# A change to a kernel

A Trainium2 kernel in Tile. Each change is traced through the code before it is run; then its result is given, and at the end why.

## The inputs

From the reference program:

~~~python
D_MODEL = 1024
BATCH = 1
SEQ = 256
DEPTH = 2
N_MIXERS = 2
S5_GROUP = 16
S5_GROUPS = D_MODEL // S5_GROUP
S5_STATE = 64
HEAD_DIM = 64
N_HEADS = D_MODEL // HEAD_DIM
D_ATTN = N_HEADS * HEAD_DIM
DILATED_PAIRS = ((128, 1), (512, 4), (2048, 16))
N_DIL_GROUPS = len(DILATED_PAIRS)
ATTN_BLOCK = 128
N_BUCKETS = 32
MAX_DISTANCE = 2048
D_FF = ((8 * D_MODEL // 3 + 127) // 128) * 128
N_EXPERTS = 8
TOP_K = 2
D_FF_EXPERT = 7 * D_MODEL // 2
N_S5_LAYERS = (DEPTH + 1) // 2
N_ATTN_LAYERS = DEPTH // 2
DEEPNORM_ALPHA = (2 * DEPTH) ** 0.25
DEEPNORM_BETA = (8 * DEPTH) ** -0.25
LN_EPS = 1e-5
NEG_INF = -1e30
kernel_name = 'hybrid_s5_dilated_attn_moe_deepnorm'
~~~

The reference program's inputs, by name, type and shape:

~~~text
x: float32 [1, 256, 1024]
s5_w_in: float32 [1, 1024, 1024]
s5_a_re: float32 [1, 64, 64]
s5_a_im: float32 [1, 64, 64]
s5_log_dt: float32 [1, 64]
s5_b_re: float32 [1, 64, 64, 16]
s5_b_im: float32 [1, 64, 64, 16]
s5_c_re: float32 [1, 64, 16, 64]
s5_c_im: float32 [1, 64, 16, 64]
s5_d: float32 [1, 1024]
s5_w_glu: float32 [1, 1024, 2048]
attn_w_qkv: float32 [1, 1024, 9216]
attn_w_o: float32 [1, 1024, 1024]
rel_bias: float32 [32, 16]
ffn_w1: float32 [1, 1024, 2816]
ffn_w3: float32 [1, 1024, 2816]
ffn_w2: float32 [1, 2816, 1024]
moe_w_router: float32 [1, 1024, 8]
moe_w1: float32 [1, 8, 1024, 3584]
moe_w3: float32 [1, 8, 1024, 3584]
moe_w2: float32 [1, 8, 3584, 1024]
ln_g: float32 [2, 2, 1024]
ln_b: float32 [2, 2, 1024]
~~~

## The kernel

This version passes the check below. Parts that the changes do not touch are left out, as marked.

~~~python
import math
from contextlib import ExitStack
import numpy as np
import concourse.bass as bass
import concourse.tile as tile
from concourse import mybir
from concourse._compat import with_exitstack
F32 = mybir.dt.float32
F32R = mybir.dt.float32r
I32 = mybir.dt.int32
U32 = mybir.dt.uint32
ACTF = mybir.ActivationFunctionType
ALU = mybir.AluOpType
AX = mybir.AxisListType
PSUM = bass.MemoryType.PSUM
DRAM = bass.MemoryType.DRAM
D, S, G, P, C, H = 1024, 256, 64, 64, 16, 16
FF, FE, E = 2816, 3584, 8
NFP = FF // 256
NJ = FE // 512
ALPHA = 4.0 ** 0.25
EPS = 1e-5
NEG = -1e30
MAGIC = 12582912.0
NVEC = 9
# ... lines 26 to 33 stand in the diff
    def __init__(self, nc, seq, raw, pairs):
        self.nc, self.seq = nc, seq
        self.free, self.pairs = list(raw), list(pairs)
        self.loaded, self.ready = {}, {}
        self.nload = self.nsplit = self.cur = 0
        self.last, self.gone = [], []
        self.load()
    def cuts(self, i, tail):
        if i == 0:
            return [lambda q, c=c: q[:, 1024 * c:1024 * c + 1024] for c in range(2)]
        if i < len(self.seq) - tail:
            return [lambda q: q]
        return [lambda q, c=c: q.rearrange("p (f c) -> p f c", c=1024)[:, :, 512 * c:512 * c + 512] for c in range(2)]
    def load(self):
        while self.free and self.nload < len(self.seq):
# ... lines 49 to 53 left out
            t = self.free.pop(0)
# ... lines 55 to 58 left out
    def add(self, raw=(), pairs=()):
        self.free.extend(raw)
        self.pairs.extend(pairs)
        self.load()
    def split(self, upto, eng=None):
        while self.nsplit in self.loaded and self.nsplit <= upto:
            i = self.nsplit
            _, n, s = self.seq[i]
            if s:
                if not self.pairs:
                    return
                t = self.loaded.pop(i)
                pair = self.pairs.pop(0)
                hi, lo = pair
                for cut in self.cuts(i, 6):
                    t_, h_, l_ = (cut(q[:, 0:n]) for q in (t, hi, lo))
                    self.nc.scalar.copy(out=h_, in_=t_)
                    (eng or self.nc.vector).tensor_tensor(out=l_, in0=t_, in1=h_, op=ALU.subtract)
                self.ready[i] = pair
                self.back(t)
            else:
                self.ready[i] = self.loaded.pop(i)
            self.nsplit += 1
            self.load()
    def retire(self, buf):
        self.gone.append(buf)
        self.free, self.pairs = ([p for p in q if p is not buf] for q in (self.free, self.pairs))
    def back(self, buf):
        if not any(buf is g for g in self.gone):
            (self.pairs if isinstance(buf, tuple) else self.free).append(buf)
    def release(self):
        for p in self.last:
            self.back(p)
        self.last = []
        self.load()
    def take(self):
        self.split(self.cur)
        self.cur += 1
        return self.ready.pop(self.cur - 1)
    def get(self, ahead=9, hold=False, eng=None):
        if not hold:
            self.release()
        self.split(self.cur + ahead, eng)
        p = self.ready.pop(self.cur)
        self.last.append(p)
        self.cur += 1
        return p
@with_exitstack
def trunk(ctx: ExitStack, tc: tile.TileContext, a, out, dbg=None):
    nc = tc.nc
    ctx.enter_context(tc.manual_schedule())
    V, A, T, Q = nc.vector, nc.scalar, nc.tensor, nc.gpsimd
# ... lines 111 to 113 left out
    def pool(name, bufs=1, **k):
        return tc.tile_pool(name=name, bufs=bufs, reuse_waits="tile", **k)
# ... lines 116 to 118 left out
    dram = ctx.enter_context(tc.tile_pool(name="dram", bufs=1, space=DRAM))
    raw = [ring.tile([128, 2048], F32, name=f"raw{i}") for i in range(4)]
    pairs = []
    seq = []
    for i in range(4):
        seq.append((a["w_in"][i], 2048, False))
    for i in range(8):
        seq.append((a["w_glu"][i], 2048, True))
    for i in range(3 * NFP):
        seq.append((a["ffn"][i], 2048, True))
# ... lines 129 to 132 left out
    for i in range(4):
        seq.append((a["w_o"][i], 2048, True))
# ... lines 135 to 141 left out
    moe_seq = []
    for n in range(E * NJ + 1):
        for m, qs in ((n, range(4)), (n - 1, (4, 5))):
            if 0 <= m < E * NJ:
                moe_seq += [(piece(m // NJ, 6 * (m % NJ) + q), 2048, False) for q in qs]
    idn = const.tile([128, 160], F32, name="idn")
    ident, ident4 = idn[:, 0:128], idn[:, 128:160]
    uni = const.tile([128, 256], F32, name="uni")
    lnT = const.tile([128, 4, 2, 8], F32, name="lnT")
    ones, iota = uni[:, 0:128], uni[:, 128:256]
    xT = [act.tile([128, 8, S], F32R, name=f"xT{i}") for i in range(2)]
    s5 = ExitStack()
    sp = s5.enter_context(pool("s5", side="right"))
    pm = s5.enter_context(pool("s5m", side="right"))
    prep = ExitStack()
# ... lines 157 to 162 left out
    A.dma_start(out=x0T[:, 0:4, :], in_=a["xT"][:, 0:4, :])
    A.dma_start(out=x0T[:, 4:8, :], in_=a["xT"][:, 4:8, :])
    A.dma_start(out=bb, in_=a["s5b"])
    A.dma_start(out=idn, in_=a["ident"])
    A.dma_start(out=cc, in_=a["s5c"])
    ws = Stream(nc, seq + moe_seq, raw, pairs)
    A.dma_start(out=uni, in_=a["uni"][:, 0:256])
    A.dma_start(out=lnT, in_=a["lnT"])
# ... lines 171 to 183 left out
        V.scalar_tensor_tensor(out=o, in0=in0, scalar=s, in1=in1, op0=op0, op1=op1)
        return o
    def tt(in0, in1, op, o=None):
        o = tmp() if o is None else o
        V.tensor_tensor(out=o, in0=in0, in1=in1, op=op)
        return o
    M_, A_, S_ = ALU.mult, ALU.add, ALU.subtract
    done = {}
    def expo(z, key):
# ... lines 193 to 196 left out
        n = ts(t, MAGIC + 127.0, S_)
# ... lines 198 to 208 left out
        V.tensor_scalar(out=e, in0=t.bitcast(I32), scalar1=23, scalar2=None, op0=ALU.logical_shift_left)
        yield
        done[key] = stt(p, 1.0, e.bitcast(F32), A_, M_, o=p)
    def sincos(th, key):
        t = ts(th, 2.0 / math.pi, M_, MAGIC, A_)
        yield
        n = ts(t, MAGIC, S_)
# ... lines 216 to 222 left out
        r2 = tt(r, r, M_)
# ... lines 224 to 226 left out
        s = tt(s, r2, M_, o=s)
# ... lines 228 to 230 left out
        s = tt(s, r2, M_, o=s)
        yield
        s = tt(s, r, M_, o=s)
        yield
        s = tt(s, r, A_, o=s)
# ... lines 236 to 238 left out
        c = tt(c, r2, M_, o=c)
# ... lines 240 to 242 left out
        c = tt(c, r2, M_, o=c)
# ... lines 244 to 250 left out
        k = ts(k, MAGIC, S_, o=k)
# ... lines 252 to 281 left out
        V.reciprocal(out=den, in_=den)
# ... lines 283 to 316 left out
        tt(c, c, M_, o=c2)
        stt(s_, 2.0, c, M_, M_, o=sc)
        q = tt(s_, s_, M_, o=sqt)
        yield
        tt(c2, q, S_, o=c2)
# ... lines 322 to 341 left out
    def big(ap):
# ... lines 343 to 360 left out
    tt(mag, mag, M_, o=r2t)
# ... lines 362 to 366 left out
    py = ps.enter_context(pool("ps_y", bufs=2, space=PSUM))
# ... lines 368 to 383 left out
        A.copy(out=uT[:, m:m + 2], in_=pu)
# ... lines 385 to 392 left out
    def place(u, dst, sign=1.0):
        for h in range(2):
            pp = slice(64 * h, 64 * h + 64)
            A.mul(out=dst[pp, ..., C * h:C * h + C], in_=sets[u][0][pp], mul=sign)
    for h in range(2):
        pp = slice(64 * h, 64 * h + 64)
        cs_ = slice(C * h, C * h + C)
        A.copy(out=cpad[pp, 0, :, cs_], in_=cc[pp, 0])
        A.mul(out=cpad[pp, 1, :, cs_], in_=cc[pp, 1], mul=-1.0)
# ... lines 402 to 415 left out
        tt(e, r2t, M_, o=o)
# ... lines 417 to 450 left out
        A.copy(out=rtab[m % 2][:, :, 1:64], in_=r2t[:, 4 * m:4 * m + 4, None].to_broadcast([128, 4, 63]))
# ... lines 452 to 496 left out
    def s5_out(m, p):
# ... lines 498 to 500 left out
        for i in range(4):
            for eo in (1, 0):
                for jj in range(4):
                    r = p[:, i, jj].rearrange("p c t -> p (c t)")
                    q = slice(32 * jj, 32 * jj + 32)
                    T.matmul(y[q, 1, :] if eo else y[q, 0, 1:128], lhsT=cpad[:, 2 - 2 * eo + i // 2, 4 * m + jj, :],
                             rhs=r if eo else r[:, 0:127], start=False, stop=True, tile_position=(0, 32 * jj),
                             skip_group_check=True)
# ... lines 509 to 512 left out
        A.copy(out=gT[0][:, m, :], in_=gt)
# ... lines 514 to 529 left out
        A.mul(out=dd[:, m, :], in_=ident, mul=prm[:, 96 + m:97 + m])
# ... lines 531 to 537 left out
    pairs.extend(tuple(ringp.tile([128, 2048], F32R, name=f"sp{i}_{h}") for h in range(2)) for i in range(2))
    ws.add(pairs=pairs)
# ... lines 540 to 547 left out
        T.matmul(pb_, lhsT=o[:, 384:384 + H], rhs=o[:, 0:384], start=True, stop=True)
        A.copy(out=vs, in_=pb_)
        A.dma_start(out=vecs[:, 3 * i:3 * i + 3, :], in_=vs.rearrange("p (a b) -> p a b", b=128))
# ... lines 551 to 553 left out
    def glu(n, vg, hf, pp, tag):
# ... lines 555 to 558 left out
        for t in range(2):
            for k in range(4):
                kk = 4 * hf + k
                x_ = [g_[:, kk, t * 128:t * 128 + 128] for g_ in gT]
# ... lines 563 to 589 left out
    x1 = [xx[:, D * i:D * i + D] for i in range(2)]
# ... lines 591 to 599 left out
    pairs.append(tuple(ring2.tile([128, 2048], F32R, name=f"sp2_{h}") for h in range(2)))
# ... lines 601 to 603 left out
    ws.add(pairs=pairs[2:] + [pair4])
    lst = work.tile([128, 2, 2, 6], F32, name="lst", bufs=1)
# ... lines 606 to 612 left out
    def residual_steps(t, n, src):
        xs = x1[t][:, n * 512:n * 512 + 512]
        return [lambda: V.scalar_tensor_tensor(out=xs, in0=xs, scalar=ALPHA, in1=src, op0=M_, op1=A_),
                lambda: V.bn_stats(out=lst[:, t, n, :], in_=xs)]
    def ln_power(t):
        mv, q = lmv[:, t, :], lr_[:, t]
        V.bn_aggr(out=mv, in_=lst[:, t])
        V.tensor_scalar(out=q[:, 0:1], in0=mv[:, 1:2], scalar1=EPS, scalar2=None, op0=A_)
        Q.tensor_tensor(out=q[:, 1:2], in0=q[:, 0:1], in1=mhalf, op=ALU.pow)
# ... lines 622 to 624 left out
        V.scalar_tensor_tensor(out=w_, in0=y, scalar=v, in1=y, op0=M_, op1=M_)
        V.tensor_scalar(out=w_, in0=w_, scalar1=-0.5, scalar2=1.5, op0=M_, op1=A_)
        V.tensor_tensor(out=y, in0=y, in1=w_, op=M_)
    def ln_scale(t):
        ln_root(t)
        for n in range(2):
            xs = x1[t][:, n * 512:n * 512 + 512]
# ... lines 632 to 640 left out
    def turned(i, t, tr, lnw=None, plain=None):
        cs = slice(t * 128, t * 128 + 128)
        f_ = lnw.tile([128, 8, 128], F32, tag="lnf", name="lnf") if plain is None else plain[:, :, cs]
        for j in range(5):
            if j < 4:
                g_, b_ = ([lnT[:, i, q, k:k + 1] for k in (j, 4 + j)] for q in range(2))
# ... lines 647 to 668 left out
        A.activation(out=sg, in_=glu_o[n, 1][t], func=ACTF.Sigmoid)
# ... lines 670 to 679 left out
    A.copy(out=sv[0], in_=glu_o[1, 0][0])
    V.tensor_copy(out=sv[1], in_=glu_o[1, 0][1])
# ... lines 682 to 684 left out
    for t in range(2):
        for kk in range(8):
            x_ = [g_[:, kk, t * 128:t * 128 + 128] for g_ in gT]
# ... lines 688 to 694 left out
    last = [None, None, g1[0], None, g1[1], None, g1[2], lambda: ln_power(1), lambda: ln_scale(1)]
# ... lines 696 to 703 left out
    def gated_in(ab):
        sl = fw.tile([128, 2, 256], F32, tag="sl", name="sl")
        A.activation(out=sl, in_=ab[0], func=ACTF.Silu)
        V.tensor_tensor(out=sl, in0=sl, in1=ab[1], op=M_)
        return sl
    def hidden(fp, sl):
        hh = fw.tile([128, 2, 256], F32R, tag="hh", name="hh")
        hl = fw.tile([128, 2, 256], F32R, tag="hl", name="hl")
        A.copy(out=hh, in_=sl)
        V.tensor_tensor(out=hl, in0=sl, in1=hh, op=S_)
# ... lines 714 to 737 left out
    for i, b in enumerate(btab):
        hs = slice(4 * i, 4 * i + 4)
        for cl in range(2):
            pp = slice(64 * cl, 64 * cl + 64)
# ... lines 742 to 754 left out
    for fp in range(1, NFP):
        ab = []
        for i in range(2):
# ... lines 758 to 765 left out
            if fp == 1 and i == 0:
                p_ = ptn.tile([128, 2, 256], F32, tag="tr", name="h0")
                for t in range(2):
                    for f in range(2):
                        T.transpose(p_[:, f, t * 128:t * 128 + 128], h0[:, t, f * 128:f * 128 + 128], ident)
                hidden(0, p_)
        if fp == 1:
            trs.close()
            pacc = accs.enter_context(pool("ps_f", space=PSUM, side="right"))
            acc = [[pacc.tile([128, 512], F32, name=f"facc{t}{n}") for n in range(2)] for t in range(2)]
        hidden(fp, gated_in(ab))
        if fp < NFP - 1:
            w = [q.rearrange("p (f c) -> p f c", c=1024) for q in ws.get()]
# ... lines 779 to 782 left out
    w2 = [[q.rearrange("p (f c) -> p f c", c=1024) for q in ws.get(9, hold=i == 1, eng=Q)] for i in range(2)]
# ... lines 784 to 788 left out
    ln_power(0)
# ... lines 790 to 793 left out
    pvs_ = ExitStack()
    pv = pvs_.enter_context(pool("ps_v", bufs=1, space=PSUM))
    trs = ExitStack()
    ptn = trs.enter_context(pool("ps_n1", bufs=2, space=PSUM))
    lnw = trs.enter_context(pool("lnw1", bufs=1, side="right"))
    ws.retire(pair4)
    ov = [pv.tile([128, 512], F32, tag=f"v{t}", name=f"pv{t}")[:, 0:384] for t in range(2)]
    w = [[q[:, 0:1536].rearrange("p (k c) -> p k c", c=384) for q in ws.get(1 - hf, hold=hf == 1)] for hf in range(2)]
    def values(t, kk, w):
        x_ = [q[:, kk, t * 128:t * 128 + 128] for q in xT]
        for ip, (s_, m_) in enumerate(passes(x_, [q[:, kk % 4, :] for q in w])):
            T.matmul(ov[t], lhsT=s_, rhs=m_, start=(kk == 0 and ip == 0), stop=(kk == 7 and ip == 2))
    for t in range(2):
        weave(turned(1, t, flips(t, ptn), lnw),
              [] if t else after(residual_steps(1, 1, acc[1][1])))
        ws.split(ws.cur + 9 * t, V if t else Q)
        for kk in korder:
            values(t, kk, w[kk // 4])
# ... lines 812 to 815 left out
    for t in range(2):
        dump(f"x2_{t}", x1[t])
    gbs.close()
    xps.close()
    ring4 = ctx.enter_context(pool("ring4", side="right"))
    ws.add([ring4.tile([128, 2048], F32, name=f"raw{i}") for i in range(8, 11)])
    oTs = ExitStack()
    oTp = oTs.enter_context(pool("oT", side="right"))
    oT = [oTp.tile([128, 8, 256], F32R, name=f"oT{i}") for i in range(2)]
    with ExitStack() as e:
        ats, scs = ExitStack(), ExitStack()
        ap_ = ats.enter_context(pool("attn", side="right"))
        aw = ats.enter_context(pool("attnw", bufs=2, side="right"))
        pqk = e.enter_context(pool("ps_qk", bufs=2, space=PSUM))
        psc = scs.enter_context(pool("ps_sc", bufs=2, space=PSUM))
        ptr = scs.enter_context(pool("ps_tr", bufs=1, space=PSUM))
        po = scs.enter_context(pool("ps_o", bufs=1, space=PSUM))
        qT, kT = ([[None] + [ap_.tile([128, 256], F32, name=f"{n}T{i}{g}") for g in (1, 2)] for i in range(2)] for n in "qk")
        qq, kk_ = (ap_.tile([128, 2, 256], F32R, name=n) for n in ("qq", "kk"))
        ql = ap_.tile([128, 256], F32R, name="ql")
        def undilated(o):
            hs = [slice(64 * h2, 64 * h2 + 64) for h2 in range(2)]
            for h2 in range(2):
                A.mul(out=qq[hs[h2], h2, :], in_=o[hs[h2], 0, :], mul=0.125)
            for h2 in range(2):
                A.copy(out=kk_[hs[h2], h2, :], in_=o[hs[h2], 1, :])
            for h2 in range(2):
                V.scalar_tensor_tensor(out=ql[hs[h2], :], in0=o[hs[h2], 0, :], scalar=0.125, in1=qq[hs[h2], h2, :],
                                       op0=M_, op1=S_)
                V.tensor_tensor(out=kk_[hs[1 - h2], h2, :], in0=o[hs[h2], 1, :], in1=kk_[hs[h2], h2, :], op=S_)
                Q.tensor_copy(out=qq[hs[1 - h2], h2, :], in_=qq[hs[h2], h2, :])
        vt = [[ap_.tile([128, 384], F32, name=f"v{i}{t}") for t in range(2)] for i in range(2)]
        def attn_steps(hp):
# ... lines 849 to 851 left out
            def scores(h2, t):
                s = psc.tile([128, 3, 128], F32, tag="sc", name="sc")
                hs = slice(64 * h2, 64 * h2 + 64)
                T.matmul(s[:, 0:3 - t:2 - t, :], lhsT=qq[:, h2, t * 128:t * 128 + 128], rhs=kk_[:, h2, :],
                         start=True, stop=False)
                T.matmul(s[:, 0:3 - t:2 - t, :], lhsT=ql[hs, t * 128:t * 128 + 128], rhs=kk_[hs, h2, :],
                         start=False, stop=True, tile_position=(64 * h2, 0))
                for g in (1, 2):
                    for cl in range(2):
                        c0 = 64 * ((g - 1) ^ cl)
                        cs = slice(t * 128 + 64 * cl, t * 128 + 64 * cl + 64)
                        T.matmul(s[64 * cl:64 * cl + 64, 1 + t, c0:c0 + 64], lhsT=qT[par][g][hs, cs], rhs=kT[par][g][hs, cs],
                                 start=True, stop=True, tile_position=(64 * h2, 64 * cl))
                h = 2 * hp + h2
                lg = aw.tile([128, 384], F32, tag="lg", name="lg", bufs=2)
                m = aw.tile([128, 4], F32, tag="mx", name="mx", bufs=4)
# ... lines 868 to 875 left out
            def flip(h2, t):
# ... lines 877 to 879 left out
                for i in range(3):
                    at = (0, 2, 1)[i] if t == 0 else i
                    T.transpose(p_[:, at, :], pr[h2, t][:, i * 128:i * 128 + 128], ident)
                A.copy(out=pT[h2][:, :, t, :], in_=p_)
            def pvs():
                o = po.tile([128, 256], F32, tag="o", name="o")
                def mm(h2, c0, c1, lhsT, rhs, start, stop):
                    T.matmul(o[64 * h2:64 * h2 + 64, c0:c1], lhsT=lhsT[:, 64 * h2:64 * h2 + 64], rhs=rhs, start=start,
                             stop=stop, tile_position=(0, 64 * h2), skip_group_check=True)
# ... lines 889 to 897 left out
                A.copy(out=oT[0][:, hp, :], in_=o)
                V.tensor_tensor(out=oT[1][:, hp, :], in0=o, in1=oT[0][:, hp, :], op=S_)
# ... lines 900 to 902 left out
            st_ = [at.get(i) for i in range(27)]
# ... lines 904 to 910 left out
        for hp in range(8):
            par = hp % 2
            for g in gorder(hp):
                w = [q.rearrange("p (k c) -> p k c", c=256) for q in ws.get()]
                o = pqk.tile([128, 2, 256], F32, tag="qk", name="qkp")
                for qk in range(2):
                    for k in range(8):
                        w_ = [q[:, k, qk * 128:qk * 128 + 128] for q in w]
                        for ip, (s_, m_) in enumerate(passes(w_, [q[:, k, :] for q in xT])):
                            T.matmul(o[:, qk, :], lhsT=s_, rhs=m_, start=(k == 0 and ip == 0), stop=(k == 7 and ip == 2))
# ... lines 921 to 924 left out
                else:
                    A.mul(out=qT[par][g], in_=o[:, 0, :], mul=0.125)
                    V.tensor_copy(out=kT[par][g], in_=o[:, 1, :])
            if hp:
                ov = [pv.tile([128, 512], F32, tag=f"v{t}", name=f"pv{t}")[:, 0:384] for t in range(2)]
                for hf in range(2):
                    w = [q[:, 0:1536].rearrange("p (k c) -> p k c", c=384) for q in ws.get()]
# ... lines 932 to 937 left out
            if hp in (2, 4, 6):
                ws.add(bts[hp // 2 - 1:hp // 2])
            for t, f in ((0, A.copy), (1, V.tensor_copy)):
# ... lines 941 to 949 left out
        def out_proj(t, n, kk, w):
            x_ = [q[:, kk, t * 128:t * 128 + 128] for q in oT]
            for ip, (s_, m_) in enumerate(passes(x_, [q[:, kk % 4, :] for q in w])):
                T.matmul(wo[n][t], lhsT=s_, rhs=m_, start=(kk == 0 and ip == 0), stop=(kk == 7 and ip == 2))
        for n in range(2):
            w = [q.rearrange("p (k c) -> p k c", c=512) for q in ws.get()]
            for kk in range(4):
                for t in range(2):
                    out_proj(t, n, kk, w)
                    next(prev, None)
        w = [[q.rearrange("p (k c) -> p k c", c=512) for q in ws.get(9, hold=n == 1)] for n in range(2)]
        for kk in range(4, 7):
            for n in range(2):
                out_proj(0, n, kk, w[n])
# ... lines 964 to 968 left out
        ws.add(bts[3:])
        for n in range(2):
            out_proj(0, n, 7, w[n])
        for n in range(2):
            for kk in range(4, 8):
                out_proj(1, n, kk, w[n])
        oTs.close()
        mo = ctx.enter_context(pool("moe", side="right"))
        ring5 = ctx.enter_context(pool("ring5", side="right"))
        rws = ExitStack()
        rw = rws.enter_context(pool("rt", side="right"))
        x3T = rw.tile([128, 8, 256], F32, name="x3T")
        wr = rw.tile([128, 8, 32], F32, name="wr")
        uni2 = rw.tile([128, 136], F32, name="uni2")
        upper, pick = uni2[:, 0:128], uni2[:, 128:136]
        for t_, s_ in ((wr, a["w_router"]), (uni2, a["uni"][:, 256:392])):
            Q.dma_start(out=t_, in_=s_)
        ws.release()
# ... lines 987 to 993 stand in the diff
        r1 = residual_steps(1, 0, wo[0][1])
        r1[0]()
        ln_scale(0)
        r1[1]()
        ptn = e.enter_context(pool("ps_n2", bufs=2, space=PSUM))
        pr_ = e.enter_context(pool("ps_r", space=PSUM))
        by_e, by_i = (mo.tile([128, 8, 8], F32, name=f"by_{q}") for q in "ei")
        mask, rank, gate = (by_e[:, 2 * q:2 * q + 2] for q in range(3))
        cst = mo.tile([128, 32], F32, name="cst")
        Q.dma_start(out=cst, in_=a["uni"][:, 392:424])
# ... lines 1004 to 1018 stand in the diff
            V.tensor_tensor(out=ex, in0=ex, in1=dn, op=M_)
            V.tensor_tensor(out=o1, in0=o1, in1=dn[:, :, None].to_broadcast([128, 2, 8]), op=M_)
            V.tensor_tensor(out=o2, in0=o2, in1=ex[:, :, None].to_broadcast([128, 2, 8]), op=M_)
            V.tensor_tensor(out=gate, in0=o1, in1=o2, op=A_)
        def counts(pp):
            o = pp.tile([128, 8], F32, tag="tt", name="cn")
            for t in range(2):
                T.matmul(o, lhsT=ones, rhs=mask[:, t, :], start=(t == 0), stop=(t == 1))
            V.tensor_copy(out=by_e[:, 6, :], in_=o)
            V.tensor_copy(out=by_e[:, 7, :], in_=cst[:, 0:8])
            V.scalar_tensor_tensor(out=key, in0=o, scalar=8.0, in1=cst[:, 8:16], op0=M_, op1=A_)
            V.tensor_tensor(out=cube[:, 0, 0:7, 0:7], in0=key[:, None, 1:8].to_broadcast([128, 7, 7]),
                            in1=key[:, 1:8, None].to_broadcast([128, 7, 7]), op=ALU.is_gt)
            V.tensor_copy(out=place, in_=cst[:, 16:24])
            V.tensor_reduce(out=place[:, 1:8], in_=cube[:, 0, 0:7, 0:7], axis=AX.X, op=A_)
        def order():
            V.tensor_tensor(out=by_i, in0=place[:, None, :].to_broadcast([128, 8, 8]),
                            in1=cst[:, 16:24][:, :, None].to_broadcast([128, 8, 8]), op=ALU.is_equal)
            V.tensor_tensor(out=cube, in0=by_e[:, :, None, :].to_broadcast([128, 8, 8, 8]),
                            in1=by_i[:, None, :, :].to_broadcast([128, 8, 8, 8]), op=M_)
            V.tensor_reduce(out=by_i, in_=cube, axis=AX.X, op=A_)
            V.tensor_copy(out=cint[:, 0:8], in_=by_i[0:1, 7, :])
            V.tensor_tensor(out=key, in0=by_i[:, 6, :], in1=cst[:, 24:32], op=S_)
            V.tensor_reduce(out=place[:, 0:1], in_=key, axis=AX.X, op=ALU.max)
            V.tensor_scalar(out=place[:, 0:1], in0=place[:, 0:1], scalar1=0.0, scalar2=None, op0=ALU.max)
            V.tensor_copy(out=cint[:, 8:9], in_=place[0:1, 0:1])
            first.extend([0] + [nc.values_load(cint[0:1, i:i + 1], engines=[mybir.EngineType.SP], min_val=0,
                                               max_val=(E - 1) * PIECES) for i in range(1, E)])
            ws.load()
        xh = [q.rearrange("p (t k) c -> p t (k c)", t=2) for q in xT]
# ... lines 1049 to 1055 left out
        def rows(t, hf, pp, tag):
            o = pp.tile([128, 4, 128], F32, tag=tag, name="xb")
            for k in range(4):
                T.transpose(o[:, k, :], x3T[:, 4 * hf + k, t * 128:t * 128 + 128], ident)
            xbs[t, hf] = o.rearrange("p a b -> p (a b)")
        def parts(t, hf):
            c = slice(512 * hf, 512 * hf + 512)
            A.copy(out=xh[0][:, t, c], in_=xbs[t, hf])
            V.tensor_tensor(out=xh[1][:, t, c], in0=xbs[t, hf], in1=xh[0][:, t, c], op=S_)
        def logits(t):
            cs = slice(t * 128, t * 128 + 128)
            for kk in range(2):
                for q in range(4):
                    T.matmul(lgq[32 * q:32 * q + 32, cs], lhsT=wr[:, 4 * kk + q, :], rhs=x3T[:, 4 * kk + q, cs],
                             start=(kk == 0), stop=(kk == 1), tile_position=(0, 32 * q))
            V.tensor_copy(out=lgs[:, cs], in_=lgq[:, cs])
            T.matmul(lgp[:, t, :], lhsT=lgs[:, cs], rhs=pick, start=True, stop=True)
# ... lines 1073 to 1076 left out
        weave(turned(2, 0, flips(0, ptn), None, x3T),
              [None, r[0], None, r[1], lambda: ln_power(1), lambda: logits(0), lambda: rows(0, 0, pqk, "qk"),
               lambda: ln_scale(1), lambda: best(0), lambda: rows(0, 1, pqk, "qk")])
        tr = flips(1, ptn)
        ws.add([xx])
        ws.retire(xx)
# ... lines 1083 to 1087 left out
        V.tensor_tensor(out=o1, in0=nrv, in1=idx[:, :, 0:1].to_broadcast([128, 2, 8]), op=ALU.is_equal)
        V.tensor_tensor(out=o2, in0=nrv, in1=idx[:, :, 1:2].to_broadcast([128, 2, 8]), op=ALU.is_equal)
        V.tensor_tensor(out=mask, in0=o1, in1=o2, op=A_)
        parts(0, 1)
        T.matmul(rk.rearrange("p a b -> p (a b)"), lhsT=upper, rhs=mask.rearrange("p a b -> p (a b)"),
                 start=True, stop=True)
        T.matmul(rk[:, 1, :], lhsT=ones, rhs=mask[:, 0, :], start=False, stop=True, skip_group_check=True)
        rows(1, 1, ptn, "tr")
        V.tensor_tensor(out=ex, in0=top[:, :, 1], in1=top[:, :, 0], op=S_)
        A.activation(out=ex, in_=ex, func=ACTF.Exp)
        V.tensor_copy(out=rank, in_=rk)
        one_hots(0, by_e)
        parts(1, 0)
        parts(1, 1)
    rws.close()
    pvs_.close()
    mw = ctx.enter_context(pool("moew"))
# ... lines 1105 to 1157 stand in the diff
                lo, m, oc = ((0, 64, 0), (64, 32, 256))[b]
                for hf in range(2):
# ... lines 1160 to 1171 stand in the diff
                A.copy(out=h_[:, 0:q], in_=p_[:, 0:q])
            def down(n, b):
                ee, j = divmod(n, NJ)
                h_ = hTs[n % 2]
                if b == 0:
                    got[n, 2] = [ws.take() for _ in range(2)]
                    if j == 0:
                        yp[ee] = [pyy.tile([128, 512 // (i + 1)], F32, tag=f"y{i}", name=f"y{i}") for i in range(2)]
                for hf in range(2):
                    w = got[n, 2][hf].rearrange("p (f c) -> p f c", c=1024)
                    for f in range(2):
# ... lines 1183 to 1233 stand in the diff
            for f in gather(0):
# ... lines 1235 to 1248 stand in the diff
                        gated(n, i)
                if n < NS:
                    up(n, 0, 0)
                    if not big:
                        gated(n, 0)
                if 0 < n < NS:
                    flip(n - 1)
                for _ in range(4 if n == 0 else 2):
                    aside()
                if n < NS:
                    up(n, 1, 0)
                    if not big:
                        gated(n, 1)
                if n == NS - 1:
                    if big:
                        rest()
                    if not spare:
                        nc.sync.dma_start(out=ws.free[0], in_=gain_bias(3))
                        spare.extend(ws.free.pop(0).rearrange("p (a b) -> p a b", a=2) for _ in range(2))
                if n > 0:
                    down(n - 1, 0)
                    if n == NS - 1:
                        flip(n)
                    if bigp:
# ... lines 1273 to 1294 stand in the diff
    def final(t, tot):
        gf, ot = spare
        y, w_, m = lr_[:, t, 1:2], lr_[:, t, 2:3], lmv[:, t, 0:1]
        c0 = 768 if t else 512
        for a_, b_ in ((c0, 1024), (0, 512), (512, c0)):
            if a_ == b_:
                continue
            cs = slice(a_, b_)
            xs, os = tot[a_ // 512][:, a_ % 512:(b_ - 1) % 512 + 1], ot[:, t, cs]
            if b_ == 1024:
                A.activation(out=os, in_=xs, func=ACTF.Identity, scale=y, bias=w_)
                Q.tensor_tensor(out=os, in0=os, in1=gf[:, 0, cs], op=M_)
                Q.tensor_tensor(out=os, in0=os, in1=gf[:, 1, cs], op=A_)
            else:
                V.scalar_tensor_tensor(out=os, in0=xs, scalar=m, in1=gf[:, 0, cs], op0=S_, op1=M_)
# ... lines 1310 to 1321 stand in the diff
    bucket = np.where(d < 16, d, np.minimum(big, 31))
    t5 = np.zeros((33, NVEC, 128), np.float32)
    for v in range(NVEC):
        for i in range(127):
            s = 63 - i
            if v < 7:
                off = 4 * s + 3 - v
                ok = 0 <= off <= 128
            else:
                off = 4 * s
                ok = s >= 0 and (v == 7 or s % 4 == 0)
# ... lines 1333 to 1340 left out
    uni[:, 392:424] = np.concatenate([PIECES * e, 7 - e, RANKS, CAPS])
    ident = np.zeros((128, 160), np.float32)
    ident[:, 0:128] = np.eye(128)
    ident[:, 128:160] = i[:, None] % 32 == np.arange(32)[None, :]
    return ident, uni, t5.reshape(33, NVEC * 128)
_ORDER = (4 * np.arange(64)[None, :] + np.arange(4)[:, None]).reshape(-1)
def _layout(i):
# ... lines 1348 to 1358 left out
    o["xT"] = c(x[eo].T.reshape(8, 128, S).transpose(1, 0, 2))
# ... lines 1360 to 1363 left out
    ld = np.repeat(ld.T[:, None, :], P, 1).reshape(128, 32)
    o["s5p"] = c(np.concatenate(gp + [ld, np.asarray(i["s5_d"])[0].reshape(8, 128).T], 1))
# ... lines 1366 to 1382 left out
    ident, uni, t5 = _constants()
    rb = np.concatenate([np.asarray(i["rel_bias"]), np.full((1, H), NEG, np.float32)], 0)
    o["ident"], o["uni"], o["t5"] = ident, uni, np.stack([np.concatenate([t5[:, 384 * n:384 * n + 384], rb], 1) for n in range(3)])
# ... lines 1386 to 1389 left out
    moe = np.empty((E, NJ, 6, 128, 2048), np.float32)
    for e in range(E):
        for j in range(NJ):
# ... lines 1393 to 1395 left out
    moe = moe.reshape(E * PIECES, 128, 2048)
# ... lines 1397 to 1413 left out
~~~

## The check

Each version is built for the chip and then run in the instruction-level simulator with its race detector on. The run must end, and the outputs must be finite and agree with the reference within bounds. A version can fail by a data race, a semaphore race, a deadlock, NaN or inf, wrong values, a read of memory that it has not written, or a refusal by the build. The simulator fills memory that was never written with NaN and refuses most reads of bytes that still belong to an earlier tile. Tile gives a tile its slot at its first write; tiles of one tag take their slots in the order in which the code first writes them, while other ready work may be reordered; a deadlock over slots is found when the kernel is built.

## Change 1, to the kernel above

~~~diff
--- before.py
+++ after.py
@@ -26,8 +26,10 @@
 JV = 20
 GM = (7, 8)
 PIECES = 6 * NJ
-RANKS = (7, 4, 0, 5, 1, 6, 2, 3)
+RANKS = (7, 4, 0, 5, 1, 2, 3, 6)
 CAPS = tuple(96 if i == 0 or r < 4 else 64 for i, r in enumerate(RANKS))
+GROUPS = ((0,), (1, 2, 3, 4), (5, 6, 7))
+SLOTS = max(sum(CAPS[i] for i in g) for g in GROUPS)
 def gorder(hp):
     return (1, 2, 0) if hp else (0, 1, 2)
 class Stream:
@@ -987,7 +989,7 @@
         ws.pairs = []
         parts.close()
         ring6 = ctx.enter_context(pool("ring6"))
-        ws.add([p.tile([128, 2048], F32, name=f"raw{i}") for p, r in ((ring5, (11, 12)), (ring6, range(13, 19))) for i in r])
+        ws.add([p.tile([128, 2048], F32, name=f"raw{i}") for p, r in ((ring5, (11, 12)), (ring6, range(13, 17))) for i in r])
         residual(0, 0, wo[0][0])
         residual(0, 1, wo[1][0])
         ln_power(0)
@@ -1004,15 +1006,18 @@
         key, place = (mo.tile([128, 8], F32, name=f"key{q}") for q in range(2))
         cube = mo.tile([128, 8, 8, 8], F32, name="cube")
         cint = mo.tile([1, 9], I32, name="cint")
-        O = mo.tile([128, 2, 96], F32R, name="O")
+        Ob = mo.tile([128, 2, SLOTS], F32R, name="O")
         Og = mo.tile([128, 2, 96], F32, name="Og")
         o1, o2 = (mo.tile([128, 2, 8], F32, name=f"top{i}") for i in range(2))
         ex, dn = (mo.tile([128, 2], F32, name=f"ex{i}") for i in range(2))
         nrv = iota[:, None, 0:8].to_broadcast([128, 2, 8])
-        def one_hots(i, src=by_i):
-            for t in range(2):
-                V.tensor_scalar(out=O[:, t, :], in0=iota[:, 0:96], scalar1=src[:, 2 + t, i:i + 1],
-                                scalar2=src[:, t, i:i + 1], op0=ALU.is_equal, op1=M_)
+        def one_hots(g, src=by_i):
+            c = 0
+            for i in GROUPS[g]:
+                for t in range(2):
+                    V.tensor_scalar(out=Ob[:, t, c:c + CAPS[i]], in0=iota[:, 0:CAPS[i]],
+                                    scalar1=src[:, 2 + t, i:i + 1], scalar2=src[:, t, i:i + 1], op0=ALU.is_equal, op1=M_)
+                c += CAPS[i]
         def gates():
             V.tensor_scalar(out=dn, in0=ex, scalar1=1.0, scalar2=None, op0=A_)
             V.reciprocal(out=dn, in_=dn)
@@ -1105,53 +1110,54 @@
     yw = mw.tile([128, 1024], F32, name="yw")
     sls = [mw.tile([128, 384], F32, name=f"sl{i}") for i in range(2)]
     hTs = [mw.tile([128, 3, 128], F32, name=f"h{i}") for i in range(2)]
-    OTs = [mw.tile([128, 2, 128], F32, name=f"OT{i}") for i in range(2)]
-    xes = [mw.tile([128, 8, 96], F32, name=f"xe{i}") for i in range(2)]
-    def experts(ws, pas):
-        caps = [96] * E if pas else CAPS
+    ywp = [mw.tile([128, 1024], F32R, name=f"yw{i}") for i in "hl"]
+    OTs = [mw.tile([128, 2, 128], F32R, name=f"OT{i}") for i in range(2)]
+    OTg = mw.tile([128, 2, 128], F32, name="OTg")
+    xes = [mw.tile([128, 8, sum(CAPS[i] for i in g)], F32, name=f"xe{g[0]}") for g in GROUPS[1:]]
+    xes.insert(0, xes[1][:, :, 0:CAPS[0]])
+    def experts(ws, pas, pyy):
         if pas:
-            if pas == 1:
-                V.tensor_tensor(out=by_i[:, 2:4, :], in0=by_i[:, 2:4, :], in1=cst[:, None, 24:32].to_broadcast([128, 2, 8]), op=S_)
-            else:
-                V.tensor_scalar(out=by_i[:, 2:4, :], in0=by_i[:, 2:4, :], scalar1=-96.0, scalar2=None, op0=A_)
+            V.tensor_tensor(out=by_i[:, 2:4, :], in0=by_i[:, 2:4, :], in1=cst[:, None, 24:32].to_broadcast([128, 2, 8]), op=S_)
         with ExitStack() as e:
             pa = e.enter_context(pool(f"ps_a{pas}", bufs=1, space=PSUM))
-            pto = e.enter_context(pool(f"ps_to{pas}", bufs=1, space=PSUM))
-            pyy = e.enter_context(pool(f"ps_y{pas}", bufs=1, space=PSUM))
+            pto = None if pas else e.enter_context(pool("ps_to", bufs=1, space=PSUM))
             ptt = e.enter_context(pool(f"ps_tt{pas}", bufs=2, space=PSUM))
             NS = E * NJ
             side, yp, got, ob = [], {}, {}, {}
             def aside():
                 if side:
                     side.pop(0)()
-            def gather(ee):
-                cap, x_ = caps[ee], xes[ee % 2]
+            def gather(g):
+                c, x_, o_ = sum(CAPS[i] for i in GROUPS[g]), xes[g], Ob
+                nk = 1 if g else 2
                 def step(kk):
-                    pp, tag = (pa, f"a{kk // 2}") if ee == 0 and kk % 2 else (ptt, "tt")
-                    o = pp.tile([128, 2, 96], F32, tag=tag, name="gx")
-                    for k2 in range(2):
-                        k = 2 * kk + k2
+                    pp, tag = (pa, f"a{kk // 2}") if g == 0 and kk % 2 else (ptt, "tt")
+                    o = pp.tile([128, nk * c], F32, tag=tag, name="gx").rearrange("p (a b) -> p a b", a=nk)
+                    for k2 in range(nk):
+                        k = nk * kk + k2
                         for t in range(2):
                             for hl in range(2):
-                                T.matmul(o[:, k2, 0:cap], lhsT=xh[hl][:, t, k * 128:k * 128 + 128], rhs=O[:, t, 0:cap],
+                                T.matmul(o[:, k2], lhsT=xh[hl][:, t, k * 128:k * 128 + 128], rhs=o_[:, t, 0:c],
                                          start=(t == 0 and hl == 0), stop=(t == 1 and hl == 1))
-                    (V.tensor_copy if kk % 2 else A.copy)(out=x_[:, 2 * kk:2 * kk + 2, 0:cap], in_=o[:, :, 0:cap])
-                return [lambda kk=kk: step(kk) for kk in range(4)]
+                    (V.tensor_copy if kk % 2 else A.copy)(out=x_[:, nk * kk:nk * kk + nk], in_=o)
+                return [lambda kk=kk: step(kk) for kk in range(8 // nk)]
             def back(ee):
-                cap = caps[ee]
+                cap, last = CAPS[ee], ee == E - 1 and not pas
                 for t in range(2):
                     V.tensor_scalar(out=Og[:, t, :], in0=iota[:, 0:96], scalar1=by_i[:, 2 + t, ee:ee + 1],
-                                    scalar2=by_i[:, 4 + t, ee:ee + 1], op0=ALU.is_equal, op1=M_)
+                                    scalar2=by_i[:, (4 if last else 0) + t, ee:ee + 1], op0=ALU.is_equal, op1=M_)
                 o = ptt.tile([128, 2, 128], F32, tag="tt", name="ot")
                 for t in range(2):
                     T.transpose(o[0:cap, t, :], Og[:, t, 0:cap], ident)
-                A.copy(out=OTs[ee % 2][0:cap], in_=o[0:cap])
+                A.copy(out=(OTg if last else OTs[ee % 2])[0:cap], in_=o[0:cap])
             def tiles(o, oc, lhsT, rhs, n, c, start, stop):
                 for g in range(128 // n):
                     T.matmul(o[n * g:n * g + n, oc:oc + c], lhsT=lhsT, rhs=rhs[:, c * g:c * g + c], start=start, stop=stop,
                              tile_position=(0, n * g), skip_group_check=True)
             def up(n, i, b):
-                x_ = xes[n // NJ % 2]
+                ee = n // NJ
+                g = [q for q in range(3) if ee in GROUPS[q]][0]
+                x_, x0 = xes[g], sum(CAPS[q] for q in GROUPS[g] if q < ee)
                 if b == 0:
                     got[n, i] = [ws.take() for _ in range(2)]
                     ob[n, i] = pa.tile([128, 384], F32, tag=f"a{i}", name=f"a{i}")
@@ -1160,12 +1166,12 @@
                     w = got[n, i][hf].rearrange("p (k c) -> p k c", c=512)
                     for k in range(4):
                         kk = 4 * hf + k
-                        tiles(ob[n, i], oc, x_[:, kk, lo:lo + m], w[:, k, :], m, 4 * m, not b and kk == 0, kk == 7)
-                    if b or caps[n // NJ] == 64:
+                        tiles(ob[n, i], oc, x_[:, kk, x0 + lo:x0 + lo + m], w[:, k, :], m, 4 * m, not b and kk == 0, kk == 7)
+                    if b or CAPS[n // NJ] == 64:
                         ws.back(got[n, i][hf])
                         ws.load()
             def flip(n):
-                h_, q = hTs[n % 2], 3 if caps[n // NJ] > 64 else 2
+                h_, q = hTs[n % 2], 3 if CAPS[n // NJ] > 64 else 2
                 p_ = ptt.tile([128, 3, 128], F32, tag="tt", name="ht")
                 for i in range(q):
                     T.transpose(p_[:, i, :], sls[n % 2][:, i * 128:i * 128 + 128], ident)
@@ -1183,51 +1189,21 @@
                         s_ = h_[:, 2, 64 * hf + 32 * f:64 * hf + 32 * f + 32] if b else h_[:, f, 64 * hf:64 * hf + 64]
                         tiles(yp[ee][b], 0, s_, w[:, f, :], 64 >> b, 512 >> b, j == 0 and hf == 0 and f == 0,
                               j == NJ - 1 and hf == 1 and f == 1)
-                    if b or caps[ee] == 64:
+                    if b or CAPS[ee] == 64:
                         ws.back(got[n, 2][hf])
                         ws.load()
-            def rows_of(ee, y, i):
-                (A.copy if i else V.tensor_copy)(out=yw[0:64, 512 * i:512 * i + 512], in_=y[0][64 * i:64 * i + 64, :])
-                if caps[ee] > 64:
-                    for g in (2 * i, 2 * i + 1):
-                        (V.tensor_copy if i else A.copy)(out=yw[64:96, 256 * g:256 * g + 256], in_=y[1][32 * g:32 * g + 32, :])
-            def spread(ee, t, i, o, start):
-                c = caps[ee]
-                T.matmul(o, lhsT=OTs[ee % 2][0:c, t, :], rhs=yw[0:c, 512 * i:512 * i + 512], start=start, stop=True,
-                         skip_group_check=not start)
             def scatter(ee, t, i, o):
-                spread(ee, t, i, o, True)
-                xs = x1[t][:, i * 512:i * 512 + 512]
-                if ee == 0 and not pas:
-                    V.scalar_tensor_tensor(out=xs, in0=xs, scalar=ALPHA, in1=o, op0=M_, op1=A_)
-                else:
-                    V.tensor_tensor(out=xs, in0=xs, in1=o, op=A_)
-            tot = {}
-            def carry(i):
-                tot[i] = pto.tile([128, 512], F32, tag=f"t{i}", name="tot")
-                T.matmul(tot[i], lhsT=ident, rhs=x1[0][:, 512 * i:512 * i + 512], start=True, stop=True)
-            def end_steps(ee, y):
+                c, xs = CAPS[ee], x1[t][:, i * 512:i * 512 + 512]
+                for q in range(2):
+                    T.matmul(o, lhsT=OTs[ee % 2][0:c, t, :], rhs=ywp[q][0:c, 512 * i:512 * i + 512], start=(q == 0), stop=(q == 1))
+                V.scalar_tensor_tensor(out=xs, in0=o, scalar=by_i[:, 4 + t, ee:ee + 1], in1=xs, op0=M_, op1=A_)
+            def out_steps(ee, y):
+                c = CAPS[ee]
                 for i in range(2):
                     rows_of(ee, y, i)
-                for i in range(2):
-                    spread(ee, 0, i, tot[i], False)
-                    V.bn_stats(out=lst[:, 0, i, :], in_=tot[i])
-                ln_power(0)
-                for i in range(2):
-                    scatter(ee, 1, i, pa.tile([128, 512], F32, tag=f"a{i}", name="so"))
-                    V.bn_stats(out=lst[:, 1, i, :], in_=x1[1][:, 512 * i:512 * i + 512])
-                    if i == 0:
-                        final_root(0)
-                ln_power(1)
-                final(0, tot)
-                final_root(1)
-                final(1, [x1[1][:, 512 * i:512 * i + 512] for i in range(2)])
-                for i in range(2):
-                    A.copy(out=x1[0][:, 512 * i:512 * i + 512], in_=tot[i])
-            def out_steps(ee, y):
-                for i in range(2):
-                    rows_of(ee, y, i)
-                return [lambda i=i, t=t: scatter(ee, t, i, pto.tile([128, 512], F32, tag=f"t{t}", name="so"))
+                A.copy(out=ywp[0][0:c], in_=yw[0:c])
+                V.tensor_tensor(out=ywp[1][0:c], in0=yw[0:c], in1=ywp[0][0:c], op=S_)
+                return [lambda i=i, t=t: scatter(ee, t, i, (pa if pas else pto).tile([128, 512], F32, tag=f"{'a' if pas else 't'}{t}", name="so"))
                         for i in range(2) for t in range(2)]
             if pas:
                 one_hots(0)
@@ -1235,14 +1211,14 @@
                 f()
             side.extend([lambda: back(0)] if pas else [gates, lambda: counts(ptt), order, lambda: back(0)])
             def gated(n, i):
-                c, sl = 384 if caps[n // NJ] > 64 else 256, sls[n % 2]
+                c, sl = 384 if CAPS[n // NJ] > 64 else 256, sls[n % 2]
                 if i == 0:
                     A.activation(out=sl[:, 0:c], in_=ob[n, 0][:, 0:c], func=ACTF.Silu)
                 else:
                     V.tensor_tensor(out=sl[:, 0:c], in0=sl[:, 0:c], in1=ob[n, 1][:, 0:c], op=M_)
             for n in range(NS + 1):
                 ee, j = divmod(n, NJ)
-                big, bigp = (0 <= m < NS and caps[m // NJ] > 64 for m in (n, n - 1))
+                big, bigp = (0 <= m < NS and CAPS[m // NJ] > 64 for m in (n, n - 1))
                 def rest():
                     for i in range(2):
                         up(n, i, 1)
@@ -1273,22 +1249,22 @@
                         down(n - 1, 1)
                     if (n - 1) % NJ == NJ - 1:
                         pe = (n - 1) // NJ
-                        if pe < E - 1:
+                        if pe < E - 1 or pas:
                             side.extend(out_steps(pe, yp.pop(pe)))
-                        else:
-                            end_steps(pe, yp.pop(pe))
                 if big and n < NS - 1:
                     rest()
-                if ee == E - 1 and j == 3:
-                    side.extend([lambda: carry(0), lambda: carry(1)])
                 if n == 5 and not pas:
                     for t in range(2):
                         Q.tensor_tensor(out=x1[t], in0=xh[0][:, t, :], in1=xh[1][:, t, :], op=A_)
+                        A.mul(out=x1[t], in_=x1[t], mul=ALPHA)
+                if j == 1 and ee in (0, 2):
+                    g_ = gather(1 + ee // 2)
+                    side.extend([lambda q=1 + ee // 2, f=g_[0]: (one_hots(q), f()), *g_[1:]])
                 if j == 1 and ee + 1 < E:
-                    g_ = gather(ee + 1)
-                    side.extend([lambda q=ee + 1, f=g_[0]: (one_hots(q), f()), *g_[1:], lambda q=ee + 1: back(q)])
+                    side.append(lambda q=ee + 1: back(q))
             while side:
                 aside()
+            return yp.get(E - 1)
     def final_root(t):
         ln_root(t)
         V.scalar_tensor_tensor(out=lr_[:, t, 2:3], in0=lmv[:, t, 0:1], scalar=-1.0, in1=lr_[:, t, 1:2], op0=M_, op1=M_)
@@ -1310,12 +1286,43 @@
                 V.scalar_tensor_tensor(out=os, in0=os, scalar=y, in1=gf[:, 1, cs], op0=M_, op1=A_)
         for a_, b_ in ((0, 512), (512, 768), (768, 1024)) if t else ((0, 512), (512, 1024)):
             nc.sync.dma_start(out=out[t, :, a_:b_], in_=ot[:, t, a_:b_])
+    def rows_of(ee, y, i):
+        (A.copy if i else V.tensor_copy)(out=yw[0:64, 512 * i:512 * i + 512], in_=y[0][64 * i:64 * i + 64, :])
+        if CAPS[ee] > 64:
+            for g in (2 * i, 2 * i + 1):
+                (V.tensor_copy if i else A.copy)(out=yw[64:96, 256 * g:256 * g + 256], in_=y[1][32 * g:32 * g + 32, :])
     spare = []
-    experts(ws, 0)
-    over = nc.values_load(cint[0:1, 8:9], min_val=0, max_val=256)
-    for pas in (1, 2):
-        with tc.If(over > 96 * (pas - 1)):
-            experts(Stream(nc, moe_seq, ws.free, []), pas)
+    with ExitStack() as e:
+        last = experts(ws, 0, e.enter_context(pool("ps_y0", space=PSUM)))
+        over = nc.values_load(cint[0:1, 8:9], min_val=0, max_val=256)
+        with tc.If(over > 0):
+            for pas in (1, 2):
+                with ExitStack() as e1:
+                    experts(Stream(nc, moe_seq, ws.free, []), pas, e1.enter_context(pool(f"ps_y{pas}", space=PSUM)))
+        pe = e.enter_context(pool("ps_e", space=PSUM))
+        tot, so = ([pe.tile([128, 512], F32, name=f"{n}{i}") for i in range(2)] for n in ("tot", "so"))
+        for i in range(2):
+            T.matmul(tot[i], lhsT=ident, rhs=x1[0][:, 512 * i:512 * i + 512], start=True, stop=False)
+        c = CAPS[E - 1]
+        def spread(t, i, o):
+            T.matmul(o, lhsT=OTg[0:c, t, :], rhs=yw[0:c, 512 * i:512 * i + 512], start=t == 1, stop=True)
+        for i in range(2):
+            rows_of(E - 1, last, i)
+        for i in range(2):
+            spread(0, i, tot[i])
+            V.bn_stats(out=lst[:, 0, i, :], in_=tot[i])
+        ln_power(0)
+        for i in range(2):
+            xs = x1[1][:, 512 * i:512 * i + 512]
+            spread(1, i, so[i])
+            V.tensor_tensor(out=xs, in0=xs, in1=so[i], op=A_)
+            V.bn_stats(out=lst[:, 1, i, :], in_=xs)
+            if i == 0:
+                final_root(0)
+        ln_power(1)
+        final(0, tot)
+        final_root(1)
+        final(1, [x1[1][:, 512 * i:512 * i + 512] for i in range(2)])
 def _constants():
     d = np.arange(256)
     big = 16 + (np.log(np.maximum(d, 1) / 16) / math.log(2048 / 16) * 16).astype(np.int64)
~~~

### Trace

1. The diff, hunk by hunk.
   - `RANKS`, hence `CAPS`, change. `GROUPS` and `SLOTS` are new.
   - `ring6` gives four raw buffers in place of six.
   - `O` becomes `Ob [128, 2, SLOTS]`, and `one_hots` fills it per group.
   - `ywp`, `OTg` and F32R `OTs` are new. `xes` is one tile per group, and group 0 aliases part of another.
   - `experts` takes `pyy` from outside. `pto` exists only when `pas` is 0.
   - `gather` runs per group. `back` makes unweighted one-hots except for the last expert when `pas` is 0. `up` reads at an offset `x0`.
   - `scatter` uses hi/lo halves and applies the gate. In passes 1 and 2 its PSUM tile comes from `pa`, tags `a0`/`a1`.
   - The ending moves out of `experts`, after one `tc.If(over > 0)` that holds both overflow passes.

2. Capacities. With `RANKS = (7, 4, 0, 5, 1, 2, 3, 6)` and "96 if i == 0 or r < 4", `CAPS` is (96, 64, 96, 64, 96, 96, 96, 64). The group sums are 96, 320 and 256, so `SLOTS` is 320. `RANKS` is still a permutation with 7 first, so the `is_equal` in `order` still picks one expert per position, expert 0 in position 0. Are three passes enough? A 96-slot position covers 288 of at most 256 tokens. A 64-slot position other than 0 holds at best the fifth largest load, at most 512/5 = 102, against 192. Both later passes subtract `cst[:, None, 24:32]`, which is `CAPS`, so the ranks shift correctly.

3. Does every gather operand have a writer? `one_hots(1)` writes columns 0:64, 64:160, 160:224 and 224:320, all that `rhs=o_[:, t, 0:c]` reads. Group 2 fills 0:96, 96:192 and 192:256. The PSUM tile is 320 * 4 = 1280 bytes for group 1, within one 2 KiB bank as the Trainium skill's PSUM page requires of a matmul output. In `up`, expert 4 has `x0` = 64 + 96 + 64 = 224 and ends at 320; expert 7 has 192 and ends at 256. Both match the tiles.

4. Is the alias of group 0 harmful? `xes.insert(0, xes[1][:, :, 0:CAPS[0]])` runs while the list is [xe1, xe5], so group 0 lives in `xe5`. Group 2 overwrites it from `ee == 2`, j == 1, when the ups of expert 0 (n = 0..6) have long been issued. Group 1's eight gather steps are appended at the end of n = 1 and run two per trip, n = 2..5, before expert 1 starts at n = 7. Group 2's follow the scatters of expert 1 and run in n = 17..20, before n = 35.

5. Values of `scatter` in pass 0. `back` writes `OTs` as rank one-hot times mask, and the gate comes in through `scalar=by_i[:, 4 + t, ee:ee + 1]`. `A.mul(out=x1[t], in_=x1[t], mul=ALPHA)` at n == 5 precedes the first scatter, appended at n = 7. `rows_of` writes `yw[0:c]` whole before `A.copy(out=ywp[0][0:c], in_=yw[0:c])`. `OTg` is written only for expert 7 with `not pas`, so the overflow passes leave it whole for `spread`.

6. SBUF. Two raws less is -16,384 bytes per partition. `Ob` adds 1,792, `OTg` 1,024, `ywp` 8,192, and `xes` 18,432 - 6,144 = 12,288. The net is +6,912. The total cannot be formed because most pools stand in omitted lines.

7. PSUM banks. Pass 0: `ps_y0` 2, `pa` 2, `pto` 2, `ptt` 2, in all 8. Passes 1 and 2: `ps_y0` 2 (still open for `last`), the pass's own `pyy` 2, `pa` 2, `ptt` 2, again 8. At the end `ps_y0` 2 and `ps_e` 4. This fits, and it shows why `pto` is None in the later passes: the scatter output has been put on `a0`/`a1`.

8. Who else holds `a0` and `a1`? `up` with b == 0 does `ob[n, i] = pa.tile([128, 384], F32, tag=f"a{i}", name=f"a{i}")`, and `pa` has `bufs=1`. With b == 1 it allocates nothing and writes the same `ob[n, i]` at column `oc` 256. For a 64-slot expert `gated(n, 0)` follows directly on `up(n, 0, 0)`. For a 96-slot expert `if not big` skips that, and the remaining accesses come in `rest()`: `up(n, i, 1)` and then `gated(n, i)`, called at the end of the trip (`if big and n < NS - 1: rest()`). Between `up(n, 0, 0)` and `rest()` stand the `aside()` calls.

9. Pass 1, first scatters. Expert 0's steps are appended at n = 7 and run in n = 8 and 9 under expert 1, a 64-slot expert. At n = 8, `up(8, 0, 0)` writes `a0` and `gated(8, 0)` reads it out. Then scatter t = 0 takes `a0` and t = 1 takes `a1`, whose former holder `ob[7, 1]` was read by `gated(7, 1)`. Each slot is free in time, so these trips pass.

10. Pass 1, the next scatters. At n = 14, `(n - 1) % NJ == 6` gives `pe` = 1, and `side.extend(out_steps(1, ...))` appends four scatters. At n = 15 the expert is 2, `CAPS[2]` = 96, so `big` is true. `up(15, 0, 0)` writes the first part of `ob[15, 0]` in slot `a0`, and no `gated` follows. The first `aside()` is `scatter(1, 0, 0, pa.tile(..., tag="a0"))`, whose first matmul needs the only `a0` slot. That slot becomes free once `ob[15, 0]` has had its last accesses: `up(15, 0, 1)` on the tensor engine and `gated(15, 0)` on the scalar engine, both in `rest()` at the end of trip 15.

11. Can anything break the circle? The scatter matmul waits for the release of `ob[15, 0]`; that release waits for matmuls issued after it on the same tensor engine. Under `tc.manual_schedule()` each engine issues its instructions in the order in which the kernel wrote them, so the later ones cannot overtake. `tc.manual_schedule()` offers no visible reordering, and tiles of one tag are first written in code order anyway. The wait is circular. Before the change, scatter tiles had `pto` slots of their own and `pa` served scatter only in `end_steps`, after all ups.

12. Does a small overflow at run time avoid it? No: the body of `tc.If(over > 0)` is traced and scheduled whatever `over` is, so the slot cycle is there at build. Pass 0 escapes it, since it takes `pto` with tags `t0`/`t1`.

13. The ending. `tot` and `so` own whole banks, `tot` starts with `start=True, stop=False`, and `spread(0, ...)` adds with `start=False`. `last` is live because `yp.pop` is skipped for expert 7 in pass 0. `c` = 64 rows of `yw` and `OTg` are written. This part is sound.

14. Weighing. Space is open but cannot be decided from the printed lines. The cycle over `a0` at n = 15 of pass 1 is certain on every schedule and is met while the kernel is built. The forecast is a deadlock over slots.

Verdict before the run: it deadlocks (chance of passing: 4 in 100).

### Result

The version deadlocked.

~~~text
DeadlockException: Deadlock detected!
Tile so_14369 (needed by I-14370, InstMatmult from kernel.py::1198) is waiting for a slot of tag 'a0' of pool 'ps_a1' (bufs=1); all of that tag's slots are held by a0_14347.
If the tiles on a line above must be live at the same time, raise bufs= for their tag or give some of them another tag.
  line 1415, in kernel: with tile.TileContext(nc) as tc:
~~~

## Trying a fix

Steps 8, 10 and 11 found this: `so_14369` is the first `scatter` tile of n = 15 in `ps_a1`, and `a0_14347` is `ob[15, 0]`, held until `rest()`. With all eight banks taken, the repair lends the overflow passes `ptt`, whose tiles are all read at once.

~~~diff
--- before.py
+++ after.py
@@ -1204,5 +1204,5 @@
                 A.copy(out=ywp[0][0:c], in_=yw[0:c])
                 V.tensor_tensor(out=ywp[1][0:c], in0=yw[0:c], in1=ywp[0][0:c], op=S_)
-                return [lambda i=i, t=t: scatter(ee, t, i, (pa if pas else pto).tile([128, 512], F32, tag=f"{'a' if pas else 't'}{t}", name="so"))
+                return [lambda i=i, t=t: scatter(ee, t, i, (ptt if pas else pto).tile([128, 512], F32, tag="tt" if pas else f"t{t}", name="so"))
                         for i in range(2) for t in range(2)]
             if pas:
~~~

Every `tt` tile is written and evacuated within one `gather`, `back`, `flip` or `scatter` step, so its slot never waits for a later matmul. A `[128, 512]` F32 tile fills exactly one bank, so two slots remain two banks and the total stays eight. The main risks are the unprinted SBUF total, up 6,912 bytes per partition, and a fault in the merged overflow block that the deadlock hid; passing is still more likely. Chance of passing: 77 in 100.

The patched version passed the check.

The run confirms that the slot cycle is gone and that no fault behind it shows in the check; the patched version was not run on a chip. The patch cures the fault and keeps the change. In the overflow passes `scatter` now shares two slots with the other `tt` users. Calling `rest()` before the scatters is another place to mend, but `rest()` needs `up(n, 1, 0)` first, so the scatters would have to move behind both; this was not run. The forecast's "Every `tt` tile" omits the `cn` tile of `counts(ptt)` in pass 0; `counts` reads that one out too.

## Why change 1 failed

Three things meet: `pa` has one buffer per tag, the scatter tile of n = 15 takes `a0` while `ob[15, 0]` holds it, and the last accesses of `ob[15, 0]` stay behind the scatter's first matmul in the tensor engine's issue order. The rule on first writes of one tag does not give the last of these, since `up(15, 0, 1)` writes a tile that already has its slot. Before the change `scatter` used `pto`, with tags `t0` and `t1`, and took `pa` tiles only in `end_steps`, after the last `up`.

On a chip. The build stops while the instructions are being ordered, so no program exists and nothing reaches a chip.

The trace in hindsight. The forecast was right. Steps 8 to 11 decided it: the holders of `a0`, the harmless trips n = 8 and 9, and the circle at n = 15; step 12 put it at build time.

These were recounted and hold: `CAPS`, the group sums 96, 320 and 256, the net of +6,912 bytes, eight banks in each pass and six at the end, and the gather steps in n = 2 to 5 and 17 to 20.

Step 6 left the SBUF total open because pools are left out; step 11 leaned on `tc.manual_schedule()`, whose working is not printed, to keep `up(15, 0, 1)` behind the scatter. Step 14's "certain on every schedule" therefore rests on that order: without `tc.manual_schedule()` other ready work may be reordered by the rule under "The check", and a schedule that issued `rest()` earlier could have freed `a0`. The message shows that the schedule of this build did not. The patched version differs from the failing one only in scatter's pool and tag, and both choices take one bank per tile. Its pass settles the space doubt and the bank counts, and bears out the alias in `xes` in pass 0 and the new ending. Whether that check ran the overflow passes is not shown.

To carry over. When a change moves a tile to another pool's tag, list every holder of that tag's slots and check, in each variant of the loop, that at least one slot is free or has its holder's last access issued before the new tile's first write; here the split 96-slot path kept `a0` live across the `aside()` calls.
